# A change to a kernel

A Trainium2 kernel in Tile. Each change is traced through the code before it is run; then its result is given, and at the end why.

## The inputs

From the reference program:

~~~python
D_MODEL = 1024
BATCH = 1
SEQ = 512
DEPTH = 2
DEC_BATCH = 8
DEC_SEQ = 16
PAST_LEN = 512
CHUNK = 64
Q_BLOCK = 128
EPS = 1e-6
NEG = -1e30
F_MIN = 1e-12
MLA_HEADS = 8
MLA_NOPE = 64
MLA_ROPE = 32
MLA_V = 64
MLA_Q_LORA = 384
MLA_KV_LORA = 256
ROPE_THETA = 10000.0
MLA_SCALE = (MLA_NOPE + MLA_ROPE) ** -0.5
HG_HEADS = 8
HG_DK = 64
HG_DV = 64
HG_BLOCK = 16
DF_HEADS = 8
DF_DH = 32
DF_DV = 2 * DF_DH
DF_SCALE = DF_DH ** -0.5
N_BRANCH = 3
BR_WIDTH = 512
D_FF = 2816
CONV_W = 3
IN_SIZES = (MLA_Q_LORA, MLA_KV_LORA, MLA_ROPE,
            HG_HEADS * HG_DK, HG_HEADS * HG_DK, HG_HEADS * HG_DV, HG_HEADS * HG_DV,
            DF_HEADS * 2 * DF_DH, DF_HEADS * 2 * DF_DH, DF_HEADS * DF_DV,
            N_BRANCH * D_MODEL)
IN_COLS = sum(IN_SIZES)
kernel_name = 'hybrid_stream_mla_hgrn2_diffattn'
~~~

The reference program's inputs, by name, type and shape:

~~~text
x_prompt: float32 [1, 512, 1024]
x_sample: float32 [8, 16, 1024]
cache_mla_ckv: float32 [2, 8, 512, 256]
cache_mla_krope: float32 [2, 8, 512, 32]
cache_diff_k: float32 [2, 8, 512, 8, 64]
cache_diff_v: float32 [2, 8, 512, 8, 64]
state_hgrn: float32 [2, 8, 8, 64, 64]
state_ffn_conv: float32 [2, 8, 2, 2816]
norm_mix_g: float32 [2, 1024]
w_in: float32 [2, 1024, 7328]
mla_q_norm_g: float32 [2, 384]
mla_w_uq: float32 [2, 384, 768]
mla_kv_norm_g: float32 [2, 256]
mla_w_ukv: float32 [2, 256, 1024]
hgrn_lb_logits: float32 [2, 512]
hgrn_norm_g: float32 [2, 64]
diff_lambda: float32 [2, 4, 32]
diff_norm_g: float32 [2, 64]
w_branch: float32 [2, 3, 512, 1024]
w_out: float32 [2, 1024, 1024]
norm_ffn_g: float32 [2, 1024]
ffn_w_up: float32 [2, 1024, 5632]
ffn_conv_w: float32 [2, 3, 2816]
ffn_conv_b: float32 [2, 2816]
ffn_w_down: float32 [2, 2816, 1024]
norm_final_g: float32 [1024]
~~~

## The kernel

This version passes the check below. Parts that the changes do not touch are left out, as marked.

~~~python
import math
from contextlib import ExitStack
import concourse.bass as bass
import concourse.tile as tile
from concourse import mybir
from concourse._compat import with_exitstack
F32 = mybir.dt.float32
F32R = mybir.dt.float32r
U8 = mybir.dt.uint8
AF = mybir.ActivationFunctionType
ALU = mybir.AluOpType
AX = mybir.AxisListType
# ... lines 13 to 16 left out
SEQ = 512
NB = 8
NS = 16
PAST = 512
# ... lines 21 to 26 stand in the diff
BIG = 2.0 ** 63
FF = 2816
NF = FF // 128
MLA_SCALE = 96 ** -0.5
DF_SCALE = 32 ** -0.5
C_QL, C_HQ, C_HF, C_HI, C_HG, C_DQ, C_DK, C_DV, C_G = 0, 672, 1184, 1696, 2208, 2720, 3232, 3744, 4256
LEVELS = (1, 2, 4, 8, 16, 32, 64)
@with_exitstack
def body(ctx: ExitStack, tc: tile.TileContext, i, o, depth=DEPTH):
    nc = tc.nc
    V, A, G, PE, SY = nc.vector, nc.scalar, nc.gpsimd, nc.tensor, nc.sync
    pool = ctx.enter_context(tc.tile_pool(name="sb", bufs=1))
# ... lines 39 to 48 stand in the diff
        return pool.tile(shape, dt, tag=tag, bufs=bufs or BUFS[tag], name=f"{tag}_{cnt[0]}")
    def P(tag, shape=(128, 512)):
        cnt[0] += 1
        return pp.tile(list(shape), F32, tag=tag, bufs=BUFS[tag], name=f"{tag}_{cnt[0]}")
    def C(name, shape, dt=F32, bufs=1):
        cnt[0] += 1
        return pool.tile(shape, dt, tag=name, bufs=bufs, name=f"{name}_{cnt[0]}")
    def S1(n=2):
        return T("st", [128, 16])
    ident = C("ident", [128, 128])
# ... lines 59 to 81 left out
    def copy(dst, src):
        flip[0] ^= 1
        if flip[0]:
            A.copy(dst, src)
        else:
            V.tensor_copy(dst, src)
# ... lines 88 to 114 left out
    def split(hi, lo, src):
        A.copy(hi, src)
        V.tensor_tensor(lo, src, hi.bitcast(F32), op=ALU.subtract)
    def wload(ap, k, n):
        raw = T("wr", [128, k, n])
        SY.dma_start(raw[:], ap)
        hi, lo = T("wh", [128, k, n], F32R), T("wl", [128, k, n], F32R)
        split(hi[:], lo[:], raw[:])
        return hi, lo
    def wload2(w, c0, n=256):
        w = w.rearrange("(k p) n -> p k n", p=128)
        return [wload(w[:, 4 * u:4 * u + 4, c0:c0 + n], 4, n) for u in range(2)]
    def mm3(out, pairs):
        n = len(pairs)
        for j, (a, b) in enumerate(pairs):
            PE.matmul(out, lhsT=a, rhs=b, start=(j == 0), stop=(j == n - 1))
# ... lines 131 to 133 left out
    def norm_T(xs, gsrc):
        xh = [T("xh", [128, 4, TOK], F32R) for _ in range(2)]
        xl = [T("xl", [128, 4, TOK], F32R) for _ in range(2)]
# ... lines 137 to 141 left out
        for t in range(NT):
# ... lines 143 to 148 left out
            for h in range(2):
# ... lines 150 to 154 left out
                pv = ps[:].rearrange("p (k n) -> p k n", k=4)
                hi = xh[h][:, :, t * 128:(t + 1) * 128]
                split(hi, xl[h][:, :, t * 128:(t + 1) * 128], pv)
        return xh, xl
    def projB(w, c0, xh, xl, evac, tag="mm"):
        for h in range(2):
            ps = P(tag)
            prs = []
            cs = slice(h * HT, (h + 1) * HT)
            for u in range(len(w)):
                hi, lo = w[u]
                for k in range(4):
                    a, b = hi[:, k, c0:c0 + 128], lo[:, k, c0:c0 + 128]
                    prs += [(a, xh[u][:, k, cs]), (a, xl[u][:, k, cs]), (b, xh[u][:, k, cs])]
            mm3(ps[:, :HT], prs)
            evac(h, ps[:, :HT])
    def projA(w, xh, xl, t, n, out):
        prs = []
        cs = slice(t * 128, (t + 1) * 128)
        for u in range(len(w)):
            hi, lo = w[u]
# ... lines 176 to 181 left out
    for l in range(depth):
        W_in = i["w_in"][l]
        lam_init = 0.8 - 0.6 * math.exp(-0.3 * l)
        def dst(pname, sname, t):
            if t < 4:
                return o[pname][l, 0].rearrange("t ... -> t (...)")[t * 128:(t + 1) * 128] if False else flat(o[pname][l, 0])[t * 128:(t + 1) * 128]
            a = o[sname][l]
            return flat2(a)
        def flat(a):
            return a if len(a.shape) == 2 else a.rearrange("t h d -> t (h d)")
# ... lines 192 to 198 stand in the diff
        xh, xl = norm_T(xs, i["norm_mix_g"][l])
        gqk = T("pd", [128, 640])
        SY.dma_start(gqk[:, 0:384], i["mla_q_norm_g"][l].partition_broadcast(128))
        SY.dma_start(gqk[:, 384:640], i["mla_kv_norm_g"][l].partition_broadcast(128))
        z = [T("mx", [128, 640]) for _ in range(NT)]
        krt = [C("krt", [128, 96], bufs=NT) for _ in range(NT)]
        for u, c0 in enumerate((0, 256, 416)):
            w = wload2(W_in, C_QL + c0)
            for t in range(NT):
                ps = P("mm")
                projA(w, xh, xl, t, 256, ps[:, :256])
                if u < 2:
                    copy(z[t][:, u * 256:(u + 1) * 256], ps[:, :256])
                else:
# ... lines 213 to 224 stand in the diff
            A.activation(junk[:, :384], z[t][:, 0:384], AF.Square, scale=384 ** -0.5, accum_out=st[:, 0:1])
            A.activation(junk[:, :256], z[t][:, 384:640], AF.Square, scale=256 ** -0.5, accum_out=st[:, 1:2])
            rstd(st[:, 2:4], st[:, 0:2], 1)
            if t < 4:
# ... lines 229 to 232 left out
            SY.dma_start(dst("p_ckv", "s_ckv", t), cv[:])
            if t < 4:
                ps = P("tp")
                for k in range(2):
# ... lines 237 to 243 stand in the diff
            V.tensor_tensor(kr[:, 64:96], rt[:, 0:32], rt[:, 32:64], op=ALU.add)
            G.memset(kr[:, 0:64], 0.0)
            SY.dma_start(dst("p_krope", "s_krope", t), kr[:, 64:96])
            ql = T("t", [128, 384])
            V.scalar_tensor_tensor(ql[:], z[t][:, 0:384], st[:, 2:3], gqk[:, 0:384], op0=ALU.mult, op1=ALU.mult)
            ps = P("tp")
            for k in range(3):
# ... lines 251 to 269 stand in the diff
                    qn = qns[:, hf * 256:(hf + 1) * 256].rearrange("p (h d) -> p h d", d=64)
                    qr = qt[:, :, 64:96]
                A.copy(qn, pq[:, :, 0:64])
                ra = T("a", [128, 4, 64])
                V.tensor_tensor(ra[:, :, 0:32], pq[:, :, 64:96], rope[:, 0, t][:, None, :].to_broadcast([128, 4, 32]), op=ALU.mult)
# ... lines 275 to 278 left out
                if t < 4:
                    for h in range(4):
                        PE.transpose(ps[:96, h * 128:(h + 1) * 128], qt[:, h], ident[:])
                    q = T("pd", [96, 4, 128])
                    A.activation(q[:], ps[:96].rearrange("p (h n) -> p h n", h=4), AF.Copy, scale=MLA_SCALE)
                    qT[t, hf] = q
                else:
# ... lines 286 to 293 stand in the diff
        for p in range(4):
            PE.transpose(ps[:, p * 128:(p + 1) * 128], qns[:, p * 128:(p + 1) * 128], ident[:])
        qn_s = T("t", [128, 4, 128])
        A.activation(qn_s[:], ps[:].rearrange("p (h n) -> p h n", h=4), AF.Copy, scale=MLA_SCALE)
        ps = P("tp")
        for k in range(2):
            PE.transpose(ps[:, k * 128:(k + 1) * 128], ckv4[:, k * 128:(k + 1) * 128], ident[:])
# ... lines 301 to 308 stand in the diff
            PE.transpose(ps[:96, t * 128:(t + 1) * 128], krt[t][:], ident[:])
        V.tensor_copy(krT[64:96], ps[64:96])
        w_ukv = i["mla_w_ukv"][l].rearrange("(k p) n -> p k n", p=128)
        KT = [T("mx", [96, 512]) for _ in range(8)]
        vtok = [T("pd", [128, 512]) for _ in range(4)]
        wuv = [T("pd", [128, 2, 4, 64]) for _ in range(2)]
        wuk = [T("a", [128, 2, 2, 128]) for _ in range(2)]
        for f in range(2):
# ... lines 317 to 321 left out
            hi, lo = T("wh", [128, 2, 2, 256], F32R), T("wl", [128, 2, 2, 256], F32R)
# ... lines 323 to 335 left out
            for t in range(4):
                ps = P("mm")
                cs = slice(t * 128, (t + 1) * 128)
                mm3(ps[:, :256], [pr for k in range(2) for pr in (
                    (ckh[:, k, cs], hi[:, 1, k]), (ckl[:, k, cs], hi[:, 1, k]),
                    (ckh[:, k, cs], lo[:, 1, k]))])
# ... lines 342 to 348 stand in the diff
                for p in range(4):
                    PE.matmul(ps[:, p * 128:(p + 1) * 128], lhsT=wuk[p // 2][hh * 64:(hh + 1) * 64, p % 2, k],
# ... lines 351 to 425 stand in the diff
            tp = P("tp")
            for kt in range(4):
                PE.transpose(tp[:, kt * 128:(kt + 1) * 128], e[:, kt * 128:(kt + 1) * 128], ident[:])
            copy(at[:, :512], tp[:])
# ... lines 430 to 432 left out
            ov = P("ov")
# ... lines 434 to 438 left out
            for k in range(2):
                copy(ola[:, k, :, b], ov[:, k * 128:(k + 1) * 128].rearrange("p (h n) -> p h n", h=8))
        ov = P("ov")
        for h in range(8):
            for k in range(2):
                PE.matmul(ov[:, h * 64:(h + 1) * 64], lhsT=ola[:, k, h], rhs=wuv[h // 4][:, k, h % 4],
# ... lines 445 to 452 stand in the diff
        V.tensor_tensor(dl[:, 0], dl[:, 0], dl[:, 1], op=ALU.mult)
        V.tensor_tensor(dl[:, 2], dl[:, 2], dl[:, 3], op=ALU.mult)
        V.tensor_reduce(lam[:, 0:1], dl[:, 0], axis=AX.X, op=ALU.add)
        V.tensor_reduce(lam[:, 1:2], dl[:, 2], axis=AX.X, op=ALU.add)
        A.activation(lam[:, 2:4], lam[:, 0:2], AF.Exp)
        V.tensor_tensor(lam[:, 4:5], lam[:, 3:4], lam[:, 2:3], op=ALU.subtract)
        V.tensor_scalar(lam[:, 5:6], lam[:, 4:5], -lam_init, None, op0=ALU.add)
        nlam = lam[:, 5:6]
        gd = C("gd", [128, 1])
        gh = C("gh", [128, 1])
        for hh in range(2):
            SY.dma_start(gd[hh * 64:(hh + 1) * 64], i["diff_norm_g"][l][:, None])
# ... lines 465 to 484 stand in the diff
            for t in range(NT):
                ps = P("mm")
                projA(w, xh, xl, t, 256, ps[:, :256])
# ... lines 488 to 528 stand in the diff
                        PE.transpose(tp[:, k * 128:(k + 1) * 128], e[0][:, k * 128:(k + 1) * 128], ident[:])
                    at = T("a", [128, 512])
                    A.copy(at[:, :nk], tp[:, :nk])
                    for k in range(q + 1):
                        PE.matmul(ov[:, q * 128 + hh * 64:q * 128 + (hh + 1) * 64], lhsT=at[:, k * 128:(k + 1) * 128],
                                  rhs=dv[k][:, blk * 128 + hh * 64:blk * 128 + (hh + 1) * 64], start=(k == 0), stop=(k == q))
            on = T("t", [128, 512])
            headnorm(on[:].rearrange("p (h d) -> p h d", d=64), ov[:], 8, S1())
# ... lines 537 to 553 stand in the diff
                b = bh * 4 + b4
                kc = [T("pd", [128, 512]) for _ in range(4)]
                vc = [T("pd", [128, 512]) for _ in range(4)]
                for kt in range(4):
# ... lines 558 to 590 stand in the diff
                for kt in range(4):
                    PE.transpose(tp[:, kt * 128:(kt + 1) * 128], e[0][:, kt * 128:(kt + 1) * 128], ident[:])
                copy(at[:, :512], tp[:])
                tp = P("tp")
                PE.transpose(tp[:, :128], e[0][:, 512:640], ident[:])
                copy(at[:, 512:640], tp[:, :128])
                for blk in range(4):
                    for kt in range(5):
                        vv = vc[kt] if kt < 4 else dv[4]
                        PE.matmul(ov[32 * blk:32 * blk + 32, b4 * 128:(b4 + 1) * 128],
                                  lhsT=at[:, kt * 128 + 32 * blk:kt * 128 + 32 * blk + 32],
                                  rhs=vv[:, blk * 128:(blk + 1) * 128], start=(kt == 0), stop=(kt == 4),
                                  tile_position=(0, 32 * blk))
# ... lines 604 to 612 left out
            V.tensor_tensor(on[:], ov[:].rearrange("p (b d) -> p b d", b=4), bc(st[:, 12:16], 128), op=ALU.mult)
            tp = P("tp")
            tv = tp[:].rearrange("p (k h b n) -> p k h b n", k=4, h=2, b=4)
            for b4 in range(4):
                PE.transpose(tv[:, :, :, b4, :], on[:, b4], ident[:])
# ... lines 618 to 626 stand in the diff
            wb = i["w_branch"][l, n].rearrange("(k p) n -> p k n", p=128)
            res = []
            for u in range(4):
                wg = wload2(W_in, C_G + n * D + u * 256)
# ... lines 631 to 637 stand in the diff
                    if first:
                        mx[blk] = T("mx", [128, TOK])
                    def ev2(h, ps):
                        cs = slice(h * HT, (h + 1) * HT)
                        V.scalar_tensor_tensor(mx[blk][:, cs] if first else sg[:, cs], sg[:, cs], 1.0, ps, op0=ALU.add, op1=ALU.mult)
                    projB([w], c * 128, [ohh], [oll], ev2)
# ... lines 644 to 649 stand in the diff
            for t in range(NT):
                ps = P("mm")
                projA(w, xh, xl, t, 256, ps[:, :256])
                copy(hv_[t][:, u * 256:(u + 1) * 256], ps[:, :256])
        for u in range(2):
            w = wload2(W_in, C_HG + u * 256)
            for t in range(NT):
                ps = P("mm")
                projA(w, xh, xl, t, 256, ps[:, :256])
# ... lines 659 to 665 stand in the diff
            for c in range(2):
                q = T("pd", [128, TOK])
                qs.append(q)
                def evq(h, ps):
                    s = q[:, h * HT:(h + 1) * HT]
# ... lines 671 to 674 left out
            for c in range(2):
                p = 2 * u + c
                q = qs[c]
                k, Pt, X = T("pd", [128, TOK]), T("pd", [128, TOK]), T("pd", [128, TOK])
# ... lines 679 to 698 left out
                at = [T("a", [128, NT, 128]) for _ in range(2)]
# ... lines 700 to 702 left out
                for li, H in enumerate(LEVELS):
# ... lines 704 to 706 left out
                    E = T("e", [128, TOK])
                    ev4, pv, xv, qv, kv4 = v4(E), v4(Pt), v4(X), v4(q), v4(k)
                    A.activation(ev4[:, :, 1], pv[:, :, 1], AF.Exp)
                    V.tensor_tensor(ev4[:, :, 1], ev4[:, :, 1], qv[:, :, 1], op=ALU.mult)
                    if H == 1:
                        G.tensor_copy(ev4[:, :, 0], kv4[:, :, 0])
                    else:
# ... lines 714 to 730 stand in the diff
                A.activation(X[:], X[:], AF.Exp)
                V.tensor_tensor(q[:], q[:], Pt[:], op=ALU.mult)
                V.tensor_tensor(k[:], k[:], X[:], op=ALU.mult)
                kt_ = T("e", [128, NT, 128])
# ... lines 735 to 741 left out
                ov = P("ov")
                S = None
                for t in range(4):
                    if t:
                        PE.matmul(ov[:, t * 128:(t + 1) * 128], lhsT=q[:, t * 128:(t + 1) * 128], rhs=S[:], start=True, stop=False)
                    for hh in range(2):
                        hs = slice(hh * 64, (hh + 1) * 64)
# ... lines 749 to 751 left out
                    sp = P("tp")
                    PE.matmul(sp[:, :128], lhsT=kt_[:, t], rhs=hv_[t][:, p * 128:(p + 1) * 128], start=True, stop=True)
                    Sn = Sbd[t % 2]
                    for hh in range(2):
                        hs = slice(hh * 64, (hh + 1) * 64)
# ... lines 757 to 764 left out
                def fin(ovp, cols, n):
# ... lines 766 to 768 left out
                    tp = P("tp")
                    for t in range(n):
                        tt = t if n == 4 else 4
# ... lines 772 to 783 stand in the diff
                        PE.matmul(ip[hs, b * NS:(b + 1) * NS], lhsT=S0[hs, b], rhs=q[hs, 512 + b * NS:528 + b * NS],
                                  start=True, stop=True)
                isb = T("t", [128, 128])
                copy(isb[:], ip[:, :128])
                ov = P("ov")
                for hh in range(2):
                    hs = slice(hh * 64, (hh + 1) * 64)
                    PE.matmul(ov[:, hs], lhsT=at[hh][:, 4], rhs=hv_[4][:, p * 128 + hh * 64:p * 128 + (hh + 1) * 64],
# ... lines 792 to 798 stand in the diff
                    G.tensor_tensor(vb[:], hv_[4][:, p * 128 + hh * 64:p * 128 + (hh + 1) * 64][:, None, :].to_broadcast([128, NB, 64]),
                                    bc(bsel[:], 64), op=ALU.mult)
                    PE.matmul(sp[hs], lhsT=kt_[:, 4, hs], rhs=vb[:].rearrange("p b d -> p (b d)"), start=True, stop=True)
                tot = Pt[:, 512:640].rearrange("p (b n) -> p b n", n=NS)[:, :, NS - 1]
                V.tensor_tensor(S0[:], S0[:], bc(tot, 64), op=ALU.mult)
# ... lines 804 to 811 stand in the diff
        for blk in range(8):
# ... lines 813 to 819 stand in the diff
                SY.dma_start(x2[h][:, 4], i["x_sample"][:, :, h * 512:(h + 1) * 512].rearrange("b t d -> (b t) d"))
            else:
                SY.dma_start(x2[h][:], xpark[h])
        for u in range(4):
            w = wload2(i["w_out"][l], u * 256)
# ... lines 825 to 829 left out
        xh, xl = norm_T(x2, i["norm_ffn_g"][l])
        cw = T("pd", [128, NF, 20])
        for g in range(6):
            n = min(512, FF - g * 512)
            row = T("t", [20, 512])
            cs = slice(g * 512, g * 512 + n)
# ... lines 836 to 846 left out
        for u in range(NF // 2):
# ... lines 848 to 873 left out
            wv = wload2(up, FF + u * 256)
            for c in range(2):
# ... lines 876 to 880 left out
                def evv(h, ps):
                    if h == 0:
                        V.scalar_tensor_tensor(md[:, :HT], cc[:, 2:2 + HT], 0.5, ps, op0=ALU.mult, op1=ALU.mult)
                    else:
# ... lines 885 to 891 stand in the diff
            for k in range(n):
                PE.transpose(tp[:18, k * 128:(k + 1) * 128], cvo[:, 4 * g + k], ident[:])
            row = T("t", [18, 512])
            copy(row[:, :n * 128], tp[:18, :n * 128])
            cs = slice(g * 512, g * 512 + n * 128)
            SY.dma_start(o["p_conv"][l, 0, :, cs], row[0:2, :n * 128])
# ... lines 898 to 905 stand in the diff
                for k in range(n):
                    split(hi[:, k], lo[:, k], mid[4 * g + k][:])
                for kp in range(n // 2):
                    wh, wl = wload(dn[:, 4 * g + 2 * kp:4 * g + 2 * kp + 2, s * 512:(s + 1) * 512], 2, 512)
                    for t in range(NT):
                        cs = slice(t * 128, (t + 1) * 128)
# ... lines 912 to 920 left out
        xs = x2
# ... lines 922 to 930 left out
    for t in range(NT):
        st = S1()
# ... lines 933 to 937 left out
        for h in range(2):
            V.scalar_tensor_tensor(xs[h][:, t], xs[h][:, t], st[:, 3:4], gb[h][:], op0=ALU.mult, op1=ALU.mult)
            hs = slice(h * 512, (h + 1) * 512)
# ... lines 941 to 965 left out
    for li, H in enumerate(LEVELS):
        tp = np.arange(64)
        t = (tp // H) * 2 * H + H + tp % H
        masks[:, li] = (t[None, :] // (2 * H) == s[:, None] // (2 * H)) & ((s[:, None] // H) % 2 == 0)
    hh = (s // 16) % 2
# ... lines 971 to 992 left out
~~~

## The check

Each version is built for the chip and then run in the instruction-level simulator with its race detector on. The run must end, and the outputs must be finite and agree with the reference within bounds. A version can fail by a data race, a semaphore race, a deadlock, NaN or inf, wrong values, a read of memory that it has not written, or a refusal by the build. The simulator fills memory that was never written with NaN and refuses most reads of bytes that still belong to an earlier tile. Tile gives a tile its slot at its first write; tiles of one tag take their slots in the order in which the code first writes them, while other ready work may be reordered; a deadlock over slots is found when the kernel is built.

## Change 1, to the kernel above

~~~diff
--- before.py
+++ after.py
@@ -21,6 +21,7 @@
 TOK = SEQ + NB * NS
 NT = TOK // 128
 HT = TOK // 2
+TUNE = {}
 EPS = 1e-6
 F_MIN = 1e-12
 NEG = -1e30
@@ -39,10 +40,11 @@
     pp = ctx.enter_context(tc.tile_pool(name="ps", bufs=1, space=PSUM))
     dp = ctx.enter_context(tc.tile_pool(name="dr", bufs=1, space=DRAM))
     BUFS = {
-        "wr": 2, "wh": 3, "wl": 3, "xh": 2, "xl": 2, "oh": 2, "ol": 2,
-        "mx": 8, "pd": 18, "e": 4, "a": 2, "t": 2, "st": 12,
-        "mm": 2, "sc": 2, "tp": 1, "ov": 1,
+        "wr": 2, "wh": 3, "wl": 3, "xh": 2, "xl": 2, "ob": 3,
+        "mx": 8, "pd": 16, "g": 2, "e": 5, "a": 3, "t": 2, "st": 12,
+        "mm": 2, "sc": 3, "tp": 2, "ov": 1,
     }
+    BUFS.update(TUNE)
     cnt = [0]
     def T(tag, shape, dt=F32, bufs=None):
         cnt[0] += 1
@@ -192,7 +194,7 @@
         def flat2(a):
             return a.rearrange("b t d -> (b t) d") if len(a.shape) == 3 else a.rearrange("b t h d -> (b t) (h d)")
         if l == 0:
-            xs = [T("oh", [128, NT, 512]) for _ in range(2)]
+            xs = [T("ob", [128, NT, 512]) for _ in range(2)]
             for h in range(2):
                 SY.dma_start(xs[h][:, 0:4], i["x_prompt"][0, :, h * 512:(h + 1) * 512].rearrange("(t p) d -> p t d", p=128))
                 SY.dma_start(xs[h][:, 4], i["x_sample"][:, :, h * 512:(h + 1) * 512].rearrange("b t d -> (b t) d"))
@@ -213,12 +215,14 @@
                     copy(z[t][:, 512:640], ps[:, 96:224])
                     V.tensor_copy(krt[t][:, 0:32], ps[:, 224:256])
         w_uq = i["mla_w_uq"][l].rearrange("(k p) n -> p k n", p=128)
-        uq = [wload(w_uq[:, :, c * 256:(c + 1) * 256], 3, 256) for c in range(3)]
+        uq = [wload(w_uq[:, :, c * 384:(c + 1) * 384], 3, 384) for c in range(2)]
         oT = {}
         qT = {}
-        qr_s = []
-        ckh = T("oh", [128, 2, 512], F32R)
-        ckl = T("ol", [128, 2, 512], F32R)
+        qab_t = T("ob", [128, 2560])
+        qab = qab_t[:, :2048].rearrange("p (k b h n) -> p k b h n", k=2, b=NB, h=8)
+        qr_s = [qab_t[32 * bq:32 * bq + 32, 2048:].rearrange("p (b h n) -> p b h n", b=4, h=8) for bq in range(2)]
+        ckh = T("ob", [128, 2, 512], F32R)
+        ckl = T("ob", [128, 2, 512], F32R)
         for t in range(NT):
             st = S1()
             junk = T("t", [128, 512])
@@ -237,7 +241,7 @@
                     PE.transpose(ps[:, k * 128:(k + 1) * 128], cv[:, k * 128:(k + 1) * 128], ident[:])
                 split(ckh[:, :, t * 128:(t + 1) * 128], ckl[:, :, t * 128:(t + 1) * 128], ps[:, :256].rearrange("p (k n) -> p k n", k=2))
             kr = krt[t]
-            rt = S2 = C("krs", [128, 64], bufs=2)
+            rt = S2 = C("krs", [128, 64])
             V.tensor_tensor(rt[:, 0:32], kr[:, 0:32], rope[:, 0, t], op=ALU.mult)
             V.tensor_tensor(rt[:, 32:48], kr[:, 16:32], rope[:, 1, t, 0:16], op=ALU.mult)
             V.tensor_tensor(rt[:, 48:64], kr[:, 0:16], rope[:, 1, t, 16:32], op=ALU.mult)
@@ -251,19 +255,17 @@
                 PE.transpose(ps[:, k * 128:(k + 1) * 128], ql[:, k * 128:(k + 1) * 128], ident[:])
             qlh, qll = T("e", [128, 3, 128], F32R), T("e", [128, 3, 128], F32R)
             split(qlh[:], qll[:], ps[:, :384].rearrange("p (k n) -> p k n", k=3))
-            uqp = P("sc", (128, 2, 512))
-            for c in range(3):
+            uqp = [P("mm") for _ in range(2)]
+            for c in range(2):
                 hi, lo = uq[c]
-                dstp = uqp[:, 0, c * 256:(c + 1) * 256] if c < 2 else uqp[:, 1, 0:256]
-                mm3(dstp, [pr for k in range(3) for pr in (
+                mm3(uqp[c][:, :384], [pr for k in range(3) for pr in (
                     (qlh[:, k], hi[:, k]), (qll[:, k], hi[:, k]), (qlh[:, k], lo[:, k]))])
-            uqf = uqp[:].rearrange("p a n -> p (a n)")[:, :768].rearrange("p (h d) -> p h d", d=96)
             if t == 4:
                 qns = T("t", [128, 512])
             for hf in range(2):
                 qb = T("e", [128, 4, 96])
                 qt = qb[:]
-                pq = uqf[:, 4 * hf:4 * hf + 4]
+                pq = uqp[hf][:, :384].rearrange("p (h d) -> p h d", d=96)
                 if t < 4:
                     qn, qr = qt[:, :, 0:64], qt[:, :, 64:96]
                 else:
@@ -286,8 +288,6 @@
                     for h in range(4):
                         PE.transpose(ps[:32, h * 128:(h + 1) * 128], qr[:, h], ident[:])
                     for bq in range(2):
-                        if hf == 0:
-                            qr_s.append(T("pd", [32, 4, 8, NS]))
                         A.activation(qr_s[bq][:, :, 4 * hf:4 * hf + 4].rearrange("p b h n -> p h b n"),
                                      ps[:32].rearrange("p (h b n) -> p h b n", h=4, b=NB)[:, :, 4 * bq:4 * bq + 4], AF.Copy, scale=MLA_SCALE)
         ps = P("tp")
@@ -301,8 +301,9 @@
         PE.transpose(ps[:32, 256:384], krt[4][:, 64:96], ident[:])
         ckn = C("ckn", [128, 2, 128])
         copy(ckn[:], ps[:, :256].rearrange("p (k n) -> p k n", k=2))
-        krn = C("krn", [32, 128])
-        copy(krn[:], ps[:32, 256:384])
+        krn = C("krn", [64, 128])
+        copy(krn[0:32], ps[:32, 256:384])
+        copy(krn[32:64], ps[:32, 256:384])
         krT = T("pd", [96, 512])
         ps = P("tp")
         for t in range(4):
@@ -342,7 +343,6 @@
                 copy(vtok[t][:, f * 256:(f + 1) * 256], ps[:, :256])
         for h in range(8):
             SY.dma_start(KT[h][64:96], krT[64:96])
-        qab = T("oh", [128, 2, NB, 8, NS])
         for k in range(2):
             for hh in range(2):
                 ps = P("mm")
@@ -351,75 +351,85 @@
                               rhs=qn_s[hh * 64:(hh + 1) * 64, p], start=True, stop=True)
                 copy(qab[:, k].rearrange("p b (h two) n -> p h two b n", two=2)[:, :, hh],
                      ps[:].rearrange("p (h b n) -> p h b n", h=4, b=NB))
-        oah, oal = T("oh", [128, 4, TOK], F32R), T("ol", [128, 4, TOK], F32R)
-        def put_T(dh, dl, cols, tok):
+        oa = T("ob", [128, 4, TOK])
+        def split_o(src):
+            hi, lo = T("ob", [128, 4, TOK], F32R), T("ob", [128, 4, TOK], F32R)
+            for k in range(4):
+                split(hi[:, k], lo[:, k], src[:, k])
+            return hi, lo
+        def put_T(dst_, cols, tok):
             ps = P("tp")
             for k in range(4):
                 PE.transpose(ps[:, k * 128:(k + 1) * 128], tok[:, k * 128:(k + 1) * 128], ident[:])
-            split(dh[:, :, cols], dl[:, :, cols], ps[:].rearrange("p (k n) -> p k n", k=4))
+            copy(dst_[:, :, cols], ps[:].rearrange("p (k n) -> p k n", k=4))
         for q in range(4):
             nk = (q + 1) * 128
             ov = P("ov")
             rs = S1()
-            for pr in range(4):
-                sc = P("sc", (128, 2, 512))
-                for j in range(2):
-                    h = 2 * pr + j
-                    PE.matmul(sc[:, j, :nk], lhsT=qT[q, h // 4][:, h % 4], rhs=KT[h][:, :nk], start=True, stop=True)
-                V.memset(sc[0:64, :, nk - 64:nk], NEG)
+            for h in range(8):
+                sc = P("sc")
+                PE.matmul(sc[:, :nk], lhsT=qT[q, h // 4][:, h % 4], rhs=KT[h][:, :nk], start=True, stop=True)
+                V.memset(sc[0:64, nk - 64:nk], NEG)
                 st = S1()
-                V.tensor_reduce(st[:, 0:2], sc[:, :, :nk], axis=AX.X, op=ALU.max, negate=True)
-                for j in range(2):
-                    h = 2 * pr + j
-                    e = T("e", [128, 512])
-                    A.activation(e[:, :nk], sc[:, j, :nk], AF.Exp, bias=st[:, j:j + 1], accum_out=rs[:, h:h + 1])
-                    tp = P("tp")
-                    for k in range(q + 1):
-                        PE.transpose(tp[:, k * 128:(k + 1) * 128], e[:, k * 128:(k + 1) * 128], ident[:])
-                    at = T("a", [128, 512])
-                    copy(at[:, :nk], tp[:, :nk])
-                    for k in range(q + 1):
-                        PE.matmul(ov[:, h * 64:(h + 1) * 64], lhsT=at[:, k * 128:(k + 1) * 128],
-                                  rhs=vtok[k][:, h * 64:(h + 1) * 64], start=(k == 0), stop=(k == q))
+                V.tensor_reduce(st[:, 0:1], sc[:, :nk], axis=AX.X, op=ALU.max, negate=True)
+                e = T("e", [128, 512])
+                A.activation(e[:, :nk], sc[:, :nk], AF.Exp, bias=st[:, 0:1], accum_out=rs[:, h:h + 1])
+                tp = P("tp")
+                for k in range(q + 1):
+                    PE.transpose(tp[:, k * 128:(k + 1) * 128], e[:, k * 128:(k + 1) * 128], ident[:])
+                at = T("a", [128, 512])
+                copy(at[:, :nk], tp[:, :nk])
+                for k in range(q + 1):
+                    PE.matmul(ov[:, h * 64:(h + 1) * 64], lhsT=at[:, k * 128:(k + 1) * 128],
+                              rhs=vtok[k][:, h * 64:(h + 1) * 64], start=(k == 0), stop=(k == q))
             V.reciprocal(rs[:, 8:16], rs[:, 0:8])
             ot = T("t", [128, 512])
             V.tensor_tensor(ot[:].rearrange("p (h d) -> p h d", h=8), ov[:].rearrange("p (h d) -> p h d", h=8),
                             bc(rs[:, 8:16], 64), op=ALU.mult)
-            put_T(oah, oal, slice(q * 128, (q + 1) * 128), ot)
-        ola = T("ol", [128, 2, 8, NB, NS])
+            put_T(oa, slice(q * 128, (q + 1) * 128), ot)
+        ola = T("ob", [128, 2, 8, NB, NS])
+        snew = C("snew", [128, NB, NS])
+        for bq in range(2):
+            ps = P("tp")
+            p0 = 32 * bq
+            for b in range(4):
+                cs, bs = slice(b * NS, (b + 1) * NS), slice((4 * bq + b) * NS, (4 * bq + b + 1) * NS)
+                for k in range(2):
+                    PE.matmul(ps[:, cs], lhsT=qab[:, k, 4 * bq + b], rhs=ckn[:, k, bs], start=(k == 0), stop=False)
+                PE.matmul(ps[:, cs], lhsT=qr_s[bq][:, b], rhs=krn[p0:p0 + 32, bs], start=False, stop=True)
+            V.tensor_copy(snew[:, 4 * bq:4 * bq + 4], ps[:, :64].rearrange("p (b n) -> p b n", b=4))
+        smx = C("smx", [128, NB])
+        V.tensor_reduce(smx[:], snew[:], axis=AX.X, op=ALU.max)
         for b in range(NB):
+            p0 = 32 * (b // 4)
             kv = [T("pd", [128, 2, 256]) for _ in range(2)]
             kr = C("krc", [128, 4, 32], bufs=2)
             for u in range(2):
                 SY.dma_start(kv[u][:], i["cache_mla_ckv"][l, b, u * 256:(u + 1) * 256].rearrange("(k p) d -> p k d", p=128))
             SY.dma_start(kr[:], i["cache_mla_krope"][l, b].rearrange("(k p) d -> p k d", p=128))
-            cT = [T("pd", [128, 528]) for _ in range(2)]
+            cT = [T("pd", [128, 512]) for _ in range(2)]
             for k in range(2):
                 ps = P("tp")
                 for kt in range(4):
                     PE.transpose(ps[:, kt * 128:(kt + 1) * 128], kv[kt // 2][:, kt % 2, k * 128:(k + 1) * 128], ident[:])
-                copy(cT[k][:, :512], ps[:])
-                G.tensor_copy(cT[k][:, 512:528], ckn[:, k, b * NS:(b + 1) * NS])
-            rT = T("pd", [32, 528])
+                copy(cT[k][:], ps[:])
+            rT = T("t", [64, 512])
             ps = P("tp")
             for kt in range(4):
                 PE.transpose(ps[:32, kt * 128:(kt + 1) * 128], kr[:, kt], ident[:])
-            copy(rT[:, :512], ps[:32])
-            G.tensor_copy(rT[:, 512:528], krn[:, b * NS:(b + 1) * NS])
-            sc = P("sc", (128, 2, 512))
-            for hv in range(2):
-                cs = slice(hv * 264, (hv + 1) * 264)
-                for k in range(2):
-                    PE.matmul(sc[:, hv, :264], lhsT=qab[:, k, b], rhs=cT[k][:, cs], start=(k == 0), stop=False)
-                PE.matmul(sc[:, hv, :264], lhsT=qr_s[b // 4][:, b % 4], rhs=rT[:, cs], start=False, stop=True)
+            copy(rT[p0:p0 + 32], ps[:32])
+            sc = P("sc")
+            for k in range(2):
+                PE.matmul(sc[:], lhsT=qab[:, k, b], rhs=cT[k][:], start=(k == 0), stop=False)
+            PE.matmul(sc[:], lhsT=qr_s[b // 4][:, b % 4], rhs=rT[p0:p0 + 32], start=False, stop=True)
             st = S1()
-            V.tensor_reduce(st[:, 0:1], sc[:, :, :264], axis=AX.XY, op=ALU.max, negate=True)
+            V.tensor_reduce(st[:, 6:7], sc[:], axis=AX.X, op=ALU.max)
+            V.tensor_scalar(st[:, 0:1], st[:, 6:7], smx[:, b:b + 1], -1.0, op0=ALU.max, op1=ALU.mult)
             e = T("e", [128, 640])
             G.memset(e[:, 512:640], 0.0)
-            A.activation(e[:, 0:264], sc[:, 0, :264], AF.Exp, bias=st[:, 0:1], accum_out=st[:, 1:2])
-            A.activation(e[:, 264:512], sc[:, 1, :248], AF.Exp, bias=st[:, 0:1], accum_out=st[:, 2:3])
-            A.activation(e[:, 512 + b * NS:528 + b * NS], sc[:, 1, 248:264], AF.Exp, bias=st[:, 0:1], accum_out=st[:, 3:4])
-            V.tensor_reduce(st[:, 4:5], st[:, 1:4], axis=AX.X, op=ALU.add)
+            A.activation(e[:, 0:512], sc[:], AF.Exp, bias=st[:, 0:1], accum_out=st[:, 1:2])
+            A.activation(e[:, 512 + b * NS:528 + b * NS], snew[:, b], AF.Exp, bias=st[:, 0:1], accum_out=st[:, 2:3])
+            V.tensor_tensor(st[:, 4:5], st[:, 1:2], st[:, 2:3], op=ALU.add)
             V.reciprocal(st[:, 5:6], st[:, 4:5])
             V.tensor_scalar(e[:], e[:], st[:, 5:6], None, op0=ALU.mult)
             at = T("a", [128, 640])
@@ -445,8 +455,8 @@
                           start=(k == 0), stop=(k == 1))
         ot = T("t", [128, 512])
         copy(ot[:], ov[:])
-        put_T(oah, oal, slice(512, 640), ot)
-        oT[0] = (oah, oal)
+        put_T(oa, slice(512, 640), ot)
+        oT[0] = split_o(oa)
         lam = C("lam", [128, 8])
         dl = C("dl", [128, 4, 32])
         SY.dma_start(dl[:], i["diff_lambda"][l].partition_broadcast(128))
@@ -465,20 +475,6 @@
             SY.dma_start(gh[hh * 64:(hh + 1) * 64], i["hgrn_norm_g"][l][:, None])
         V.tensor_scalar(gh[:], gh[:], 0.5, None, op0=ALU.mult)
         V.tensor_scalar(gd[:], gd[:], 1.0 - lam_init, None, op0=ALU.mult)
-        dqT = [T("pd", [128, TOK]) for _ in range(4)]
-        dkT = [T("pd", [128, TOK]) for _ in range(4)]
-        for u in range(2):
-            w = wload2(W_in, C_DQ + u * 256)
-            for c in range(2):
-                def ev(h, ps, blk=2 * u + c):
-                    A.activation(dqT[blk][:, h * HT:(h + 1) * HT], ps, AF.Copy, scale=DF_SCALE)
-                projB(w, c * 128, xh, xl, ev)
-        for u in range(2):
-            w = wload2(W_in, C_DK + u * 256)
-            for c in range(2):
-                def ev(h, ps, blk=2 * u + c):
-                    copy(dkT[blk][:, h * HT:(h + 1) * HT], ps)
-                projB(w, c * 128, xh, xl, ev)
         dv = [T("pd", [128, 512]) for _ in range(NT)]
         for u in range(2):
             w = wload2(W_in, C_DV + u * 256)
@@ -488,41 +484,67 @@
                 copy(dv[t][:, u * 256:(u + 1) * 256], ps[:, :256])
         for t in range(NT):
             SY.dma_start(dst("p_dv", "s_dv", t), dv[t][:])
-            ps = P("tp")
-            for blk in range(4):
-                PE.transpose(ps[:, blk * 128:(blk + 1) * 128], dkT[blk][:, t * 128:(t + 1) * 128], ident[:])
-            kt_ = T("t", [128, 512])
-            copy(kt_[:], ps[:])
-            SY.dma_start(dst("p_dk", "s_dk", t), kt_[:])
-        och, ocl = T("oh", [128, 4, TOK], F32R), T("ol", [128, 4, TOK], F32R)
+        dqT, dkT = [None] * 4, [None] * 4
+        dkn = T("pd", [128, 4, 128])
+        Qz = [T("pd", [128, 2, NB, 2, NS]) for _ in range(4)]
+        def c_inproj(u):
+            w = wload2(W_in, C_DQ + u * 256)
+            for c in range(2):
+                blk = 2 * u + c
+                dqT[blk] = T("pd", [128, TOK])
+                def ev(h, ps):
+                    A.activation(dqT[blk][:, h * HT:(h + 1) * HT], ps, AF.Copy, scale=DF_SCALE)
+                projB(w, c * 128, xh, xl, ev)
+            w = wload2(W_in, C_DK + u * 256)
+            for c in range(2):
+                blk = 2 * u + c
+                dkT[blk] = T("pd", [128, TOK])
+                def ev(h, ps):
+                    copy(dkT[blk][:, h * HT:(h + 1) * HT], ps)
+                projB(w, c * 128, xh, xl, ev)
+            for blk in (2 * u, 2 * u + 1):
+                G.memset(Qz[blk][:].rearrange("p j b h n -> p (j b h n)"), 0.0)
+                for hh in range(2):
+                    for j in range(2):
+                        p0 = hh * 64 + j * 32
+                        G.tensor_copy(Qz[blk][p0:p0 + 32, j, :, hh], dqT[blk][p0:p0 + 32, 512:640].rearrange("p (b n) -> p b n", b=NB))
+                G.tensor_copy(dkn[:, blk], dkT[blk][:, 512:640])
+        def c_kout(u):
+            for t in range(NT):
+                ps = P("tp")
+                for c in range(2):
+                    PE.transpose(ps[:, c * 128:(c + 1) * 128], dkT[2 * u + c][:, t * 128:(t + 1) * 128], ident[:])
+                kt_ = T("t", [128, 256])
+                copy(kt_[:], ps[:, :256])
+                SY.dma_start(dst("p_dk", "s_dk", t)[:, u * 256:(u + 1) * 256], kt_[:])
+        oc = T("ob", [128, 4, TOK])
         def headnorm(on, ps, n, st):
             sq = T("t", [128, 512])
             A.activation(sq[:, :n * 64], ps, AF.Square)
             V.tensor_reduce(st[:, 0:n], sq[:, :n * 64].rearrange("p (h d) -> p h d", d=64), axis=AX.X, op=ALU.add)
             rstd(st[:, 0:n], st[:, 0:n], 64)
             V.tensor_tensor(on, ps.rearrange("p (h d) -> p h d", d=64), bc(st[:, 0:n], 64), op=ALU.mult)
-        def split_g(hi, lo, ps, g):
-            A.activation(hi, ps, AF.Copy, scale=g)
-            V.scalar_tensor_tensor(lo, ps, g, hi.bitcast(F32), op0=ALU.mult, op1=ALU.subtract)
+        def copy_g(dst_, ps, g):
+            A.activation(dst_, ps, AF.Copy, scale=g)
         for blk in range(4):
+            if blk % 2 == 0:
+                c_inproj(blk // 2)
             ov = P("ov")
             for q in range(4):
                 nk = (q + 1) * 128
                 for hh in range(2):
-                    sc = P("sc", (128, 2, 512))
-                    for j in range(2):
-                        p0 = hh * 64 + j * 32
-                        PE.matmul(sc[:, j, :nk], lhsT=dqT[blk][p0:p0 + 32, q * 128:(q + 1) * 128],
-                                  rhs=dkT[blk][p0:p0 + 32, :nk], start=True, stop=True)
-                    V.memset(sc[0:64, :, nk - 64:nk], NEG)
                     st = S1()
-                    V.tensor_reduce(st[:, 0:2], sc[:, :, :nk], axis=AX.X, op=ALU.max, negate=True)
                     e = [T("e", [128, 512]) for _ in range(2)]
                     for j in range(2):
-                        A.activation(e[j][:, :nk], sc[:, j, :nk], AF.Exp, bias=st[:, j:j + 1], accum_out=st[:, 2 + j:3 + j])
+                        sc = P("sc")
+                        p0 = hh * 64 + j * 32
+                        PE.matmul(sc[:, :nk], lhsT=dqT[blk][p0:p0 + 32, q * 128:(q + 1) * 128],
+                                  rhs=dkT[blk][p0:p0 + 32, :nk], start=True, stop=True)
+                        V.memset(sc[0:64, nk - 64:nk], NEG)
+                        V.tensor_reduce(st[:, j:j + 1], sc[:, :nk], axis=AX.X, op=ALU.max, negate=True)
+                        A.activation(e[j][:, :nk], sc[:, :nk], AF.Exp, bias=st[:, j:j + 1], accum_out=st[:, 2 + j:3 + j])
                     V.reciprocal(st[:, 4:6], st[:, 2:4])
-                    V.tensor_tensor(st[:, 6:7], st[:, 5:6], nlam, op=ALU.mult)
-                    V.tensor_scalar(e[1][:, :nk], e[1][:, :nk], st[:, 6:7], None, op0=ALU.mult)
+                    V.tensor_scalar(e[1][:, :nk], e[1][:, :nk], st[:, 5:6], nlam, op0=ALU.mult, op1=ALU.mult)
                     V.scalar_tensor_tensor(e[0][:, :nk], e[0][:, :nk], st[:, 4:5], e[1][:, :nk], op0=ALU.mult, op1=ALU.add)
                     tp = P("tp")
                     for k in range(q + 1):
@@ -537,17 +559,20 @@
             ps = P("tp")
             for q in range(4):
                 PE.transpose(ps[:, q * 128:(q + 1) * 128], on[:, q * 128:(q + 1) * 128], ident[:])
-            split_g(och[:, blk, 0:512], ocl[:, blk, 0:512], ps[:], gd[:])
-        dkn = T("pd", [128, 4, 128])
-        for blk in range(4):
-            G.tensor_copy(dkn[:, blk], dkT[blk][:, 512:640])
-        Qz = [T("pd", [128, 2, NB, 2, NS]) for _ in range(4)]
-        for blk in range(4):
-            G.memset(Qz[blk][:].rearrange("p j b h n -> p (j b h n)"), 0.0)
-            for hh in range(2):
-                for j in range(2):
-                    p0 = hh * 64 + j * 32
-                    V.tensor_copy(Qz[blk][p0:p0 + 32, j, :, hh], dqT[blk][p0:p0 + 32, 512:640].rearrange("p (b n) -> p b n", b=NB))
+            copy_g(oc[:, blk, 0:512], ps[:], gd[:])
+            if blk % 2:
+                c_kout(blk // 2)
+        ps = P("tp")
+        pv = ps[:, :256].rearrange("p (b j n) -> p b j n", b=NB, j=2)
+        for b in range(NB):
+            for j in range(2):
+                for blk in range(4):
+                    PE.matmul(pv[32 * blk:32 * blk + 32, b, j], lhsT=Qz[blk][:, j, b], rhs=dkn[:, blk, b * NS:(b + 1) * NS],
+                              start=True, stop=True, tile_position=(0, 32 * blk))
+        snew = C("snew", [128, NB, 2, NS])
+        V.tensor_copy(snew[:], pv)
+        smx = C("smx", [128, NB, 2])
+        V.tensor_reduce(smx[:], snew[:], axis=AX.X, op=ALU.max)
         for bh in range(2):
             ov = P("ov")
             for b4 in range(4):
@@ -558,33 +583,27 @@
                     SY.dma_start(kc[kt][:], i["cache_diff_k"][l, b, kt * 128:(kt + 1) * 128].rearrange("t h d -> t (h d)"))
                 for kt in range(4):
                     SY.dma_start(vc[kt][:], i["cache_diff_v"][l, b, kt * 128:(kt + 1) * 128].rearrange("t h d -> t (h d)"))
-                sc = [P("sc", (128, 2, 512)) for _ in range(2)]
+                sc = [P("sc") for _ in range(2)]
                 for blk in range(4):
                     tp = P("tp")
                     for kt in range(4):
                         PE.transpose(tp[:, kt * 128:(kt + 1) * 128], kc[kt][:, blk * 128:(blk + 1) * 128], ident[:])
-                    kT = T("a", [128, 528])
-                    copy(kT[:, :512], tp[:])
-                    G.tensor_copy(kT[:, 512:528], dkn[:, blk, b * NS:(b + 1) * NS])
+                    kT = T("a", [128, 512])
+                    copy(kT[:], tp[:])
                     for j in range(2):
-                        for hv in range(2):
-                            PE.matmul(sc[j][32 * blk:32 * blk + 32, hv, :264], lhsT=Qz[blk][:, j, b],
-                                      rhs=kT[:, hv * 264:(hv + 1) * 264], start=True, stop=True,
-                                      tile_position=(0, 32 * blk))
+                        PE.matmul(sc[j][32 * blk:32 * blk + 32], lhsT=Qz[blk][:, j, b], rhs=kT[:], start=True, stop=True,
+                                  tile_position=(0, 32 * blk))
                 st = S1()
                 e = [T("e", [128, 640]) for _ in range(2)]
                 for j in range(2):
-                    V.tensor_reduce(st[:, j:j + 1], sc[j][:, :, :264], axis=AX.XY, op=ALU.max, negate=True)
                     G.memset(e[j][:, 512:640], 0.0)
-                    A.activation(e[j][:, 0:264], sc[j][:, 0, :264], AF.Exp, bias=st[:, j:j + 1], accum_out=st[:, 2 + j:3 + j])
-                    A.activation(e[j][:, 264:512], sc[j][:, 1, :248], AF.Exp, bias=st[:, j:j + 1], accum_out=st[:, 4 + j:5 + j])
-                    A.activation(e[j][:, 512 + b * NS:528 + b * NS], sc[j][:, 1, 248:264], AF.Exp, bias=st[:, j:j + 1],
-                                 accum_out=st[:, 6 + j:7 + j])
+                    V.tensor_reduce(st[:, 6 + j:7 + j], sc[j][:], axis=AX.X, op=ALU.max)
+                    V.tensor_scalar(st[:, j:j + 1], st[:, 6 + j:7 + j], smx[:, b, j:j + 1], -1.0, op0=ALU.max, op1=ALU.mult)
+                    A.activation(e[j][:, 0:512], sc[j][:], AF.Exp, bias=st[:, j:j + 1], accum_out=st[:, 2 + j:3 + j])
+                    A.activation(e[j][:, 512 + b * NS:528 + b * NS], snew[:, b, j], AF.Exp, bias=st[:, j:j + 1], accum_out=st[:, 4 + j:5 + j])
                 V.tensor_tensor(st[:, 8:10], st[:, 2:4], st[:, 4:6], op=ALU.add)
-                V.tensor_tensor(st[:, 8:10], st[:, 8:10], st[:, 6:8], op=ALU.add)
                 V.reciprocal(st[:, 10:12], st[:, 8:10])
-                V.tensor_tensor(st[:, 12:13], st[:, 11:12], nlam, op=ALU.mult)
-                V.tensor_scalar(e[1][:], e[1][:], st[:, 12:13], None, op0=ALU.mult)
+                V.tensor_scalar(e[1][:], e[1][:], st[:, 11:12], nlam, op0=ALU.mult, op1=ALU.mult)
                 V.scalar_tensor_tensor(e[0][:], e[0][:], st[:, 10:11], e[1][:], op0=ALU.mult, op1=ALU.add)
                 at = T("a", [128, 640])
                 tp = P("tp")
@@ -618,9 +637,7 @@
             cs = slice(512 + bh * 64, 512 + (bh + 1) * 64)
             for hh in range(2):
                 hs = slice(hh * 64, (hh + 1) * 64)
-                split_g(och[hs, :, cs], ocl[hs, :, cs],
-                        tp[hs].rearrange("p (k h n) -> p k h n", k=4, h=2)[:, :, hh], gd[hs])
-        oT[2] = (och, ocl)
+                copy_g(oc[hs, :, cs], tp[hs].rearrange("p (k h n) -> p k h n", k=4, h=2)[:, :, hh], gd[hs])
         mx = {}
         def mix(n, first, last):
             ohh, oll = oT[n]
@@ -631,7 +648,7 @@
                 w = wload(wb[:, :, u * 256:(u + 1) * 256], 4, 256)
                 for c in range(2):
                     blk = 2 * u + c
-                    sg = T("e", [128, TOK])
+                    sg = T("g", [128, TOK])
                     def ev(h, ps):
                         A.activation(sg[:, h * HT:(h + 1) * HT], ps, AF.Tanh, scale=0.5)
                     projB(wg, c * 128, xh, xl, ev)
@@ -644,6 +661,7 @@
                     if not first:
                         G.tensor_tensor(mx[blk][:], mx[blk][:], sg[:], op=ALU.add)
         mix(0, True, False)
+        oT[2] = split_o(oc)
         hv_, hg_ = [T("pd", [128, 512]) for _ in range(NT)], [T("pd", [128, 512]) for _ in range(NT)]
         for u in range(2):
             w = wload2(W_in, C_HI + u * 256)
@@ -659,7 +677,7 @@
                 s = hg_[t][:, u * 256:(u + 1) * 256]
                 A.activation(s, ps[:, :256], AF.Tanh, scale=0.5)
                 V.scalar_tensor_tensor(s, s, 1.0, ps[:, :256], op0=ALU.add, op1=ALU.mult)
-        obh, obl = T("oh", [128, 4, TOK], F32R), T("ol", [128, 4, TOK], F32R)
+        ob = T("ob", [128, 4, TOK])
         for u in range(2):
             wq = wload2(W_in, C_HQ + u * 256)
             qs = []
@@ -714,17 +732,17 @@
                         A.activation(ev4[:, :, 0], xv[:, :, 0], AF.Exp)
                         V.tensor_tensor(ev4[:, :, 0], ev4[:, :, 0], kv4[:, :, 0], op=ALU.mult)
                     nt = n // 128
-                    ps = P("sc", (128, 2, 512))
+                    ps = [P("sc") for _ in range(2)]
                     for t in range(nt):
                         tv = E[:, t * 128:(t + 1) * 128].rearrange("p (n two h) -> p n two h", two=2, h=H)
                         for hh in range(2):
                             hs = slice(hh * 64, (hh + 1) * 64)
-                            PE.matmul(ps[:, hh, t * 64:(t + 1) * 64], lhsT=E[hs, t * 128:(t + 1) * 128],
+                            PE.matmul(ps[hh][:, t * 64:(t + 1) * 64], lhsT=E[hs, t * 128:(t + 1) * 128],
                                       rhs=tv[hs, :, 1], start=True, stop=True)
                     for hh in range(2):
                         dstv = at[hh][:, :nt].rearrange("p a (n two h) -> p a n two h", two=2, h=H)[:, :, :, 1]
                         mk = masks[:, li].rearrange("p (n h) -> p n h", h=H)[:, None].to_broadcast([128, nt, 64 // H, H])
-                        V.copy_predicated(dstv, mk, ps[:, hh, :nt * 64].rearrange("p (a n h) -> p a n h", a=nt, h=H))
+                        V.copy_predicated(dstv, mk, ps[hh][:, :nt * 64].rearrange("p (a n h) -> p a n h", a=nt, h=H))
                     V.tensor_tensor(xv[:, :, 0], xv[:, :, 0], bc(pv[:, :, 1, H - 1], H), op=ALU.add)
                     V.tensor_tensor(pv[:, :, 1], pv[:, :, 1], bc(pv[:, :, 0, H - 1], H), op=ALU.add)
                 A.activation(Pt[:], Pt[:], AF.Exp)
@@ -772,12 +790,12 @@
                         V.tensor_tensor(on[:, t * 128:(t + 1) * 128], on[:, t * 128:(t + 1) * 128],
                                         hg_[tt][:, p * 128:(p + 1) * 128], op=ALU.mult)
                         PE.transpose(tp[:, t * 128:(t + 1) * 128], on[:, t * 128:(t + 1) * 128], ident[:])
-                    split_g(obh[:, p, cols], obl[:, p, cols], tp[:, :n * 128], gh[:])
+                    copy_g(ob[:, p, cols], tp[:, :n * 128], gh[:])
                 fin(ov[:], slice(0, 512), 4)
                 S0 = T("e", [128, NB, 64])
                 for hh in range(2):
                     SY.dma_start(S0[hh * 64:(hh + 1) * 64], i["state_hgrn"][l, :, 2 * p + hh].rearrange("b k v -> k b v"))
-                ip = P("mm")
+                ip = P("sc")
                 for b in range(NB):
                     for hh in range(2):
                         hs = slice(hh * 64, (hh + 1) * 64)
@@ -792,7 +810,7 @@
                               start=True, stop=False)
                     PE.matmul(ov[:, hs], lhsT=isb[:], rhs=ident[:, hs], start=False, stop=True)
                 fin(ov[:, :128], slice(512, 640), 1)
-                sp = P("mm")
+                sp = P("sc")
                 for hh in range(2):
                     hs = slice(hh * 64, (hh + 1) * 64)
                     vb = T("t", [128, NB, 64])
@@ -804,8 +822,8 @@
                 V.tensor_tensor(S0[:], S0[:], sp[:].rearrange("p (b d) -> p b d", b=NB), op=ALU.add)
                 for hh in range(2):
                     SY.dma_start(o["s_hgrn"][l, :, 2 * p + hh].rearrange("b k v -> k b v"), S0[hh * 64:(hh + 1) * 64])
-        oT[1] = (obh, obl)
         mix(2, False, False)
+        oT[1] = split_o(ob)
         mix(1, False, True)
         mh = [T("xh", [128, 4, TOK], F32R) for _ in range(2)]
         ml = [T("xl", [128, 4, TOK], F32R) for _ in range(2)]
@@ -813,7 +831,7 @@
             hi = mh[blk // 4][:, blk % 4]
             A.activation(hi, mx[blk][:], AF.Copy, scale=0.5)
             V.scalar_tensor_tensor(ml[blk // 4][:, blk % 4], mx[blk][:], 0.5, hi.bitcast(F32), op0=ALU.mult, op1=ALU.subtract)
-        x2 = [T("oh", [128, NT, 512]) for _ in range(2)]
+        x2 = [T("ob", [128, NT, 512]) for _ in range(2)]
         for h in range(2):
             if l == 0:
                 SY.dma_start(x2[h][:, 0:4], i["x_prompt"][0, :, h * 512:(h + 1) * 512].rearrange("(t p) d -> p t d", p=128))
@@ -885,7 +903,7 @@
                         V.scalar_tensor_tensor(md[:, HT:SEQ], cc[:, 2 + HT:2 + SEQ], 0.5, ps[:, :SEQ - HT], op0=ALU.mult, op1=ALU.mult)
                         V.scalar_tensor_tensor(md[:, SEQ:].rearrange("p (b n) -> p b n", n=NS), csv[:, :, 2:18], 0.5,
                                                ps[:, SEQ - HT:].rearrange("p (b n) -> p b n", n=NS), op0=ALU.mult, op1=ALU.mult)
-                projB(wv, c * 128, xh, xl, evv)
+                projB(wv, c * 128, xh, xl, evv, 'sc')
         for g in range(6):
             n = min(4, NF - 4 * g)
             tp = P("tp")
@@ -898,8 +916,7 @@
             SY.dma_start(o["s_conv"][l, :, :, cs].rearrange("b j f -> (b j) f"), row[2:18, :n * 128])
         dn = i["ffn_w_down"][l].rearrange("(k p) n -> p k n", p=128)
         for s in range(2):
-            s2 = [P("sc", (128, 2, 512)) for _ in range(2)]
-            acc = [s2[0][:, 0], s2[0][:, 1], s2[1][:, 0], s2[1][:, 1], P("mm")[:]]
+            acc = [P(tg)[:] for tg in ("mm", "mm", "sc", "sc", "sc")]
             for g in range(6):
                 n = min(4, NF - 4 * g)
                 hi, lo = T("xh", [128, 4, TOK], F32R), T("xl", [128, 4, TOK], F32R)
~~~

### Trace

1. The diff, hunk by hunk.
- `TUNE = {}` is added and merged into `BUFS`.
- Pool tags: `oh`/`ol` (2+2) become `ob` (3); `pd` goes 18→16; `g` is new at 2; `e` becomes 5 and `a` 3. PSUM: `sc` becomes three single banks and `tp` two.
- `uq` is loaded as two pieces of 384 columns, and `uqp` is two `mm` tiles.
- `qab` and `qr_s` become views of one `ob` tile; `qr_s[1]` sits on partitions 32-63. `krn` grows to 64 partitions, and `krs` drops to 1 buffer.
- `oa`, `oc`, `ob` hold plain fp32 and are split later by `split_o`.
- MLA and diff score loops use one bank per head or per j. New-token scores move to `snew`/`smx`.
- The diff projections move into `c_inproj(u)`/`c_kout(u)`.
- The HGRN level product uses two `sc` tiles; `ip`/`sp` move to `sc`; the FFN value projection uses `'sc'`; `acc` is 2 `mm` + 3 `sc`.

2. PSUM banks. `mm` 2 + `sc` 3 + `tp` 2 + `ov` 1 = 8 banks of 2 KiB, the whole of PSUM. Each P tile is [128,512] fp32, one bank. The five `acc` tiles take both `mm` and all three `sc`. Fits.

3. SBUF bytes per partition. `oh`+`ol` were 4×10240; `ob` is 3×10240: −10240. `pd` −2×2560, `g` +2×2560. `e` and `a` +2656 each. `wr`/`wh`/`wl` go from 1024 to 1152 words over 8 slots: +4096. `snew` is +1024, `smx` +64, `krs` −256. The net is zero, so space is no new problem.

4. Can three `ob` slots deadlock? Order of first writes in layer 0: xs0, xs1, `ckh` (t=0 split), `ckl`, then `qab_t` (t=4, through `qr_s`). `ckl` and `qab_t` wait for xs, last read by `norm_T`; `x2` is fetched again from DRAM. Next, `oa` at q=0 `put_T` needs the slot of `ckh` or `ckl`, whose last readers are the f-loop's key and value products, earlier in the code. `ola` (b=0) takes the other of the two. Live: `oa`, `ola`, `qab_t`.
   `split_o(oa)` comes after the b loop and after `ola`'s matmuls, so hi/lo take the slots of `qab_t` and `ola`. `oc` (blk 0) takes `oa`'s. `split_o(oc)` stands after `mix(0, True, False)`, which frees the first pair. `ob` then takes `oc`'s slot. `oT[1] = split_o(ob)` follows `mix(2, False, False)`, freeing the second pair. `x2` needs two: one from `ob`, one after mix(1). Every wait is on an earlier reader, so there is no cycle. Layer 1 starts with `x2` as xs and repeats this.

5. `pd` at 16. MLA peak: 8 `q` + `krT` + 4 `vtok` + 2 `wuv` = 15, `gqk` being dead after t=4. Decode: `wuv` 2, `kv` 2, `cT` 2. Diff: dv 5, then for u=0 2 dqT + 2 dkT + 2 Qz + dkn = 12. u=1 wants 6 more, 18 in all. The seventeenth waits for a u=0 dqT/dkT, whose last uses are blocks 0 and 1, the G copies and `c_kout(0)`, all coded before `c_inproj(1)`. Closed. Diff decode: dv[4], dkn, 4 Qz, 8 caches = 14. HGRN: 10 + 2 q + `k, Pt, X` = 15.
   In the FFN, `cw` takes one; which tags the 22 `mid` tiles use is in left-out lines, so the sum cannot be formed there.

6. Other tags. `uq` holds 2 of 3 `wh`/`wl`. `wuk` holds 2 of 3 `a`. Within the t loop `qlh`, `qll`, `qb` take 3 of 5 `e`. `rT` on `t` is written after `qn_s` is dead. `sg` alone uses `g`. Both `mm` slots are held by `uqp`, and no other `mm` tile is requested inside that loop's printed lines.

7. Views of `qab_t`. 2·8·8·16 = 2048 columns for `qab`, 4·8·16 = 512 more for `qr_s`: 2560. `qr_s` is written on partitions 0-31 and 32-63 for hf 0 and 1 before any read. Does a ScalarE write at partition 32 from PSUM partition 0 break a rule? Both starts are on quadrant boundaries; the Trainium skill's SBUF page describes a start address and a channel count per operand, and its Vector page models different input and output start quadrants rather than forbidding them. The same holds for `copy(krn[32:64], ps[:32, 256:384])` and `copy(rT[p0:p0 + 32], ps[:32])`. No fault found.

8. Row alignment of the rope matmul. For b=4..7, p0=32: lhsT `qr_s[1]` and rhs `rT[32:64]` both start at 32; in `snew`, `krn[32:64]` does too. Only rows just written are read. Do a K=128 matmul and a K=32 one at row 32 write one bank as disjoint row tiles? Rows 32-63 lie inside the full 128 rows, so the two share array rows; the PSUM page's hazard concerns different row tiles of one mode. Matmuls complete in program order, so the accumulation stands.

9. Start flags in `snew`. MLA: each b's group (k=0 start, k=1, rope stop) finishes before the next b's start clears the bank's bits; data stay. The next group has other columns. Diff: single matmuls with start and stop, output M=32 in quadrant blk, N=16. `pv` is 8·2·16 = 256 columns, all four quadrants written for every b, j before `V.tensor_copy(snew[:], pv)`. No accumulation is lost.

10. Softmax arithmetic. Is the maximum still over 528 keys? `max` with `smx[:, b:b+1]`, then × −1.0, gives −max(old, new). Old keys go to e[0:512], new to 512+16b, the rest zeroed; sums 1 and 2 are added. The row layout (h n) of `snew` matches `sc`, both having lhsT `qab[:,k,b]`. In diff, `smx[:, b, j:j+1]` and partition 32·blk + (hh n) match as well. `st[:,5:6]` with `nlam` as two pointer scalars are both fp32; the Vector page asks that the two have the same dtype. The product recip·nlam·e equals the former one.

11. Shared tags `snew`, `smx` at one slot: the MLA copies are last read at b=7, the diff ones first written afterwards. In order.

12. Projections. `ev` reads `blk` from `c_inproj`, but `projB` calls it at once, so late binding does no harm. `dkn` and `Qz` are filled for both u before the decode reads. `c_kout(u)` writes columns 256u to 256u+255 for all five t; together all 512.

13. HGRN and `uqp`. `ps[hh]` holds nt·64 ≤ 320 columns; row tiles 0 and 64 go to separate banks. `uqp[c]` is 384 columns = 4 heads of 96, matching heads 4hf..4hf+3. `split_g` and the old `put_T` form have no printed caller left; `fin` uses `copy_g`.

14. Weighing. No printed line yields a fault. The riskiest new access is the p0=32 rope path, closed by `qr_s[b // 4][:, b % 4]` against `rT[p0:p0 + 32]`, both at partition 32. The residual risk is a slot cycle on `pd` at 16 in the unseen FFN lines. The forecast is that the version will pass.

Verdict before the run: it passes the check (chance of passing: 80 in 100).

### Result

The version passed the check.

## Why change 1 passed

A near version deadlocked:

~~~text
DeadlockException: Deadlock detected!
Tile gh_2746_16395 (needed by I-16397, InstDMACopy from kernel.py::468) is waiting for a slot of tag 'gh' of pool 'sb' (bufs=1); all of that tag's slots are held by gh_570_2412.
Tile krc_2646_15977 (needed by I-15980, InstDMACopy from kernel.py::402) is waiting for a slot of tag 'krc' of pool 'sb' (bufs=2); all of that tag's slots are held by krc_2614_15849, krc_2630_15913.
Tile ob_1122_5017 (needed by I-5019, InstTensorTensor from kernel.py::119) is waiting for a slot of tag 'ob' of pool 'sb' (bufs=3); all of that tag's slots are held by ob_1121_5016, ob_255_1309, ob_603_2718.
[cut]
~~~

From that version to this one (the hunks that bear on the fault; one other is left out):

~~~diff
--- before.py
+++ after.py
@@ -353,4 +353,9 @@
                      ps[:].rearrange("p (h b n) -> p h b n", h=4, b=NB))
         oa = T("ob", [128, 4, TOK])
+        def split_o(src):
+            hi, lo = T("ob", [128, 4, TOK], F32R), T("ob", [128, 4, TOK], F32R)
+            for k in range(4):
+                split(hi[:, k], lo[:, k], src[:, k])
+            return hi, lo
         def put_T(dst_, cols, tok):
             ps = P("tp")
@@ -450,5 +457,5 @@
         copy(ot[:], ov[:])
         put_T(oa, slice(512, 640), ot)
-        oT[0] = oa
+        oT[0] = split_o(oa)
         lam = C("lam", [128, 8])
         dl = C("dl", [128, 4, 32])
@@ -632,10 +639,7 @@
                 hs = slice(hh * 64, (hh + 1) * 64)
                 copy_g(oc[hs, :, cs], tp[hs].rearrange("p (k h n) -> p k h n", k=4, h=2)[:, :, hh], gd[hs])
-        oT[2] = oc
         mx = {}
         def mix(n, first, last):
-            ohh, oll = T("ob", [128, 4, TOK], F32R), T("ob", [128, 4, TOK], F32R)
-            for k in range(4):
-                split(ohh[:, k], oll[:, k], oT[n][:, k])
+            ohh, oll = oT[n]
             wb = i["w_branch"][l, n].rearrange("(k p) n -> p k n", p=128)
             res = []
@@ -658,4 +662,5 @@
                         G.tensor_tensor(mx[blk][:], mx[blk][:], sg[:], op=ALU.add)
         mix(0, True, False)
+        oT[2] = split_o(oc)
         hv_, hg_ = [T("pd", [128, 512]) for _ in range(NT)], [T("pd", [128, 512]) for _ in range(NT)]
         for u in range(2):
@@ -818,6 +823,6 @@
                 for hh in range(2):
                     SY.dma_start(o["s_hgrn"][l, :, 2 * p + hh].rearrange("b k v -> k b v"), S0[hh * 64:(hh + 1) * 64])
-        oT[1] = ob
         mix(2, False, False)
+        oT[1] = split_o(ob)
         mix(1, False, True)
         mh = [T("xh", [128, 4, TOK], F32R) for _ in range(2)]
~~~

The easiest place to break is the `ob` tag, cut to three slots by `"ob": 3`, because every branch output needs a source, a hi and a lo at once: `hi, lo = T("ob", ...), T("ob", ...)` in `split_o` while `src` is still read.

It holds because each split stands where only its own source is live. `oT[0] = split_o(oa)` comes after the last reads of `qab_t` and `ola` and before `oc` is first written. `oc` then takes the slot `oa` leaves. `oT[2] = split_o(oc)` waits for `mix(0, True, False)` to finish with the first pair, and `oT[1] = split_o(ob)` for `mix(2, False, False)`. The peak is three.

The near version kept `oT[0] = oa` and `oT[2] = oc` and split inside `mix`. At `mix(0)` it needed `oa`, `oc`, `ohh` and `oll`: four tiles in three slots. The message shows this: `ob_1122`, wanted by an `InstTensorTensor` (the lo subtract in `split`), waits while `ob_1121`, `ob_255` and `ob_603` hold all slots; likely `ohh`, `oa` and `oc`. `oa` frees only after the subtract that waits, and `oc` only at `mix(2)`. The `gh` and `krc` waits are likely consequences. The deciding rule is the slot count in the code, with Tile's slot at first write.

The trace in hindsight. Two clauses are loose. Step 7 gives a channel count per operand, where the SBUF page gives one count for the whole instruction. Step 10's product equals the former one only up to rounding, since `e` is now scaled by the reciprocal before `nlam`. Step 4 decided it: its order of `ob` first writes recounts to three live tiles at each `split_o`. Step 14 nevertheless called the p0=32 rope path the riskiest access; the near run shows that the `ob` order was the tighter place, which step 4 had already closed.

Recounted: step 3's net is 0 bytes per partition; step 5's 15, 12, 18, 14 and 15 hold. The FFN `pd` sum in step 5 and the residual risk in step 14 rested on left-out lines; the pass settles that no slot cycle arises there at 16. It also settles, for the simulator only, the partition-32 copies of step 7 and the shared bank of step 8; a chip run of either is not run.

To carry over. When separate tags are merged into one with fewer slots and a split is moved, list the live tiles at each first write: source, hi and lo must all fit beside every tile whose last reader stands later in the code and cannot be reordered ahead of them.
